# A change to a kernel

A Trainium2 kernel in raw Bass. Each change is traced through the code before it is run; then its result is given, and at the end why.

## The inputs

From the reference program:

~~~python
D_MODEL = 1024
BATCH = 1
SEQ = 256
DEPTH = 2
N_A = DEPTH // 2
N_B = DEPTH - N_A
D_FF = 2816
D_RNN = 1280
N_GATE_BLOCKS = 5
GATE_BW = D_RNN // N_GATE_BLOCKS
CONV_WIDTH = 4
LRU_C = 8.0
N_HEADS = 16
HEAD_DIM = D_MODEL // N_HEADS
DILATION_PAIRS = ((128, 1), (512, 4), (2048, 16))
N_GROUPS = len(DILATION_PAIRS)
DEEPNORM_ALPHA = float((2 * DEPTH) ** 0.25)
DEEPNORM_BETA = float((8 * DEPTH) ** -0.25)
LN_EPS = 1e-5
NEG_INF = -1e30
N_META = 16
CHUNK = 128
PAD = (-N_META) % CHUNK
RET_HEADS = 4
RET_DK = 48
RET_DV = 96
RET_QK = RET_HEADS * RET_DK
RET_W = RET_HEADS * RET_DV
POOL_WINDOWS = (2, 4, 8, 16)
POOL_GROUP = 64
POOL_W = len(POOL_WINDOWS) * POOL_GROUP
FOX_HEADS = 6
FOX_DH = 64
FOX_W = FOX_HEADS * FOX_DH
D_MIX = RET_W + POOL_W + FOX_W
IN_SPLITS = (RET_QK, RET_QK, RET_W, RET_W, POOL_W, FOX_W, FOX_W, FOX_W, FOX_HEADS)
D_IN = sum(IN_SPLITS)
D_FF_2 = -(-8 * D_MODEL // (3 * 256)) * 256
ROPE_BASE = 10000.0
NEG_INF_2 = -1e30
def setup_inputs(seed=0):
    out = dict(first_inputs(seed))
    for name, value in second_inputs(seed + 1).items():
        if name != "x":
            out[name + "_2"] = value
    return out
def setup_inputs(seed=0):
    import zlib
    import numpy as np
    out = dict(_drawn_inputs(seed))
    spreads = {}
    factors = {'rg_conv_b': 5.294,
     'rg_gate_b': 8.0,
     'ln_emb_g_2': 5.212,
     'ln_emb_b_2': 5.05,
     'ret_gn_g_2': 8.0,
     'ln1_g_2': 3.87,
     'ln1_b_2': 3.765,
     'ln2_g_2': 4.111,
     'ln2_b_2': 3.903}
    for name, (base, spread) in spreads.items():
        noise = np.random.default_rng([zlib.crc32(name.encode()), seed]).standard_normal(out[name].shape)
        drawn = base * np.exp(spread * noise) if base else spread * noise
        out[name] = __import__('jax').numpy.asarray(drawn.astype(out[name].dtype))
    for name, factor in factors.items():
        out[name] = (out[name] * factor).astype(out[name].dtype)
    return out
~~~

## The kernel

This version passes the check below. Parts that the changes do not touch are left out, as marked.

~~~python
import numpy as np
import concourse.bass as bass
from concourse import mybir
P = 128
D = 1024
KD = D // P
SEQ = 256
META = 16
TOK = SEQ + META
FF = 2816
KF = FF // P
HALF_F = KF // 2
# ... lines 13 to 20 left out
H_PARTS = ((0, 5), (5, 8), (8, 10))
# ... lines 22 to 29 left out
TOKEN_TILES = (slice(0, P), slice(P, SCORES))
# ... lines 31 to 56 left out
MIX_SLOT = {t: s for s, t in enumerate(MIX_ORDER)}
# ... lines 58 to 83 left out
class Stage:
    def __init__(self, name, chunks, tiles, units):
        self.name, self.chunks, self.tiles, self.units = name, chunks, tiles, units
        self.cols = tiles * P
        self.n0 = self.u0 = 0
def plan():
# ... lines 90 to 95 left out
        s += [Stage(f"mix{l}", WIN_TILES, KD, WIN_TILES), Stage(f"mixo{l}", KD, MIX_K, KD)] + ffn(4 + l)
    n, u = 0, SLOTS
    for st in s:
        st.n0, st.u0 = n, u
        n += st.chunks
        u += st.units
    for a, b in zip(s, s[1:]):
        a.next = b
    s[-1].next = None
    return s
def build(nc, x_in, meta_in, par_in, con_in, bias_in, con2_in, poolw_in, weights, out):
    fp32, fp32r = mybir.dt.float32, mybir.dt.float32r
    ALU, ACT = mybir.AluOpType, mybir.ActivationFunctionType
    AX = mybir.AxisListType
    stages = plan()
    by_name = {st.name: st for st in stages}
    first = -(-nc.sbuf_base // 32) * 32
    slab_bytes = nc.sbuf_usable_end - first - 64
    slab = nc.sbuf_tensor("slab", [P, slab_bytes // 4], fp32)
    slab.__enter__()
    cursor = [first]
    def place(name, free, dtype=fp32):
        t = nc.alloc_sbuf_tensor_at(name, [P, *free], dtype, offset=cursor[0])
        cursor[0] += -(-4 * int(np.prod(free)) // 32) * 32
        assert cursor[0] <= first + slab_bytes, name
        return t
    raw = [place(f"raw{i}", [CHUNK]) for i in range(SLOTS)]
    whi = [place(f"whi{i}", [CHUNK], fp32r) for i in range(SLOTS)]
    wlo = [place(f"wlo{i}", [CHUNK], fp32r) for i in range(SLOTS)]
    x_split = place("x_split", [2, KD, TOK], fp32r)
    x_hi, x_lo = x_split[:, 0], x_split[:, 1]
    ax = place("ax", [KD, TOK])
    r_at = cursor[0]
# ... lines 129 to 134 stand in the diff
    h_hi, h_lo = h_split[:, 0], h_split[:, 1]
    con = place("con", [3 * P])
    ident, ones_d, ones_head = con[:, 0:P], con[:, P:2 * P], con[:, 2 * P:3 * P]
    par = place("par", [N_PAR])
    ab = place("ab", [N_LN * KD])
    eps = place("eps", [1])
    sums = place("sums", [2, TOK])
    msq = place("msq", [3])
    var_t = place("var_t", [3])
    std_t = place("std_t", [3])
    rstd_t = place("rstd_t", [3])
    spare = place("spare", [1])
    frow = place("frow", [2, TOK])
    sgate = place("sgate", [2, TOK])
    prod = place("prod", [2, TOK])
    spc = place("spc", [KR])
    nspc = place("nspc", [KR])
    lser = place("lser", [5, KR])
    mix_at = cursor[0]
    uc = place("uc", [KR, SEQ])
    dec = place("dec", [KR, SEQ])
    tnh = place("tnh", [KR, SEQ])
    ybr = place("ybr", [KR, SEQ])
    cursor[0] = mix_at
    kT = place("kT", [KD, SEQ])
    v_tok = place("v_tok", [2, D])
    qT = place("qT", [2, GROUPS, SEQ])
    dist = place("dist", [GROUPS, SCORES])
    s_even = place("s_even", [2, GROUPS, SCORES])
# ... lines 164 to 169 left out
    cursor[0] = hhi_at + KD * TOK * 4
    s_odd = place("s_odd", [2, GROUPS, SCORES])
    assert cursor[0] <= hlo_at
    s_pair = (s_even, s_odd)
    cursor[0] = mix_at
# ... lines 175 to 180 left out
    cursor[0] = sq_at
    upad = place("upad", [2, CONV - 1 + SEQ])
    a2 = place("a2", [KR // 2, SEQ])
    cursor[0] = sq_at
    small = place("small", [2, 2, SEQ])
    whole = place("whole", [2, 2, SEQ])
    cursor[0] = sq_at
    osb = place("osb", [RET_HEADS, TOK])
    vf_at = cursor[0]
# ... lines 190 to 194 left out
    assert cursor[0] <= hhi_at
    cursor[0] = vf_at
    vr = place("vr", [3, TOK])
    cursor[0] = r_at
# ... lines 199 to 202 left out
    cursor[0] = hhi_at + MIX_K * TOK * 4
# ... lines 204 to 206 left out
    assert cursor[0] <= hlo_at
    cursor[0] = hlo_at + MIX_K * TOK * 4
    c_parts = place("c_parts", [TOK], fp32r)
    rot_in_at = cursor[0]
    rot_in = place("rot_in", [4, TOK])
    rtmp = place("rtmp", [2, TOK])
    rot_at = cursor[0]
    rot = place("rot", [4, TOK])
    assert cursor[0] <= hlo_at + KF * TOK * 4
    cursor[0] = rot_at
    sqh = place("sqh", [RET_HEADS, TOK])
    cursor[0] = rot_in_at
    vr_tok = place("vr_tok", [3, RET_HEADS * RET_DV])
    assert cursor[0] <= rot_at
# ... lines 221 to 223 left out
    def sem(name):
        s = nc.semaphore(name)
        sems.append(s)
        return s.__enter__()
    x_landed = [sem(f"x_landed{i}") for i in range(2)]
    par_landed = sem("par_landed")
    inputs_in = sem("inputs_in")
    zeros = sem("zeros")
    bias_landed = sem("bias_landed")
    con2_landed = sem("con2_landed")
    raw_landed = [sem(f"raw_landed{i}") for i in range(SLOTS)]
    w_hi_done = sem("w_hi_done")
    w_lo_done = sem("w_lo_done")
    chunk_used = sem("chunk_used")
    acc_free = sem("acc_free")
    x_hi_done = sem("x_hi_done")
    x_ready = sem("x_ready")
    ax_done = sem("ax_done")
    gate_done = sem("gate_done")
    small_out = sem("small_out")
    gate_whole = sem("gate_whole")
    up_whole = sem("up_whole")
    prod_done = sem("prod_done")
    half_added = sem("half_added")
    h_hi_done = sem("h_hi_done")
    h_ready = sem("h_ready")
    mean_done = sem("mean_done")
    shift_done = sem("shift_done")
    shifted = sem("shifted")
    ax_shifted = sem("ax_shifted")
# ... lines 254 to 260 stand in the diff
    var_ready = sem("var_ready")
    std_done = sem("std_done")
    rstd_done = sem("rstd_done")
    spread = sem("spread")
    xn_done = sem("xn_done")
    y_done = sem("y_done")
    out_landed = sem("out_landed")
    dve_step = sem("dve_step")
    act_step = sem("act_step")
    ser_e = sem("ser_e")
    spc_done = sem("spc_done")
    u_raw = sem("u_raw")
    pad_zero = sem("pad_zero")
    conv_done = sem("conv_done")
    u_hi_done = sem("u_hi_done")
    u_ready = sem("u_ready")
    tanh_done = sem("tanh_done")
    iu_done = sem("iu_done")
    dec_done = sem("dec_done")
    a2_done = sem("a2_done")
    v_arg = sem("v_arg")
    v_root = sem("v_root")
    gelu_done = sem("gelu_done")
    rg_prod = sem("rg_prod")
    rg_hi = sem("rg_hi")
    rg_ready = sem("rg_ready")
    vT_done = sem("vT_done")
    v_copied = sem("v_copied")
    round_scored = sem("round_scored")
    round_biased = sem("round_biased")
# ... lines 291 to 328 left out
    block = block_guard.__enter__()
# ... lines 330 to 343 left out
    def ahead(st, i, j):
        cols = st.cols
        if isinstance(i, int) and SLOTS * i + j + AHEAD >= st.chunks:
            if st.next is None:
                return None
            cols = st.next.cols
        return *at(st, i, j + AHEAD), cols
    def early_split(st, i, j):
        return (st.name == "o" or st.name.startswith("mixo")) and isinstance(i, int) and SLOTS * i + j < 2
# ... lines 353 to 355 left out
    norm_no = {name: n for n, (name, _, _) in enumerate(norms)}
    version, versions = {"start": 0}, 1
    for name, _, kind in norms:
# ... lines 359 to 361 left out
    tok0 = lambda T: TOK - T
    x_of = {}
    now = "start"
    for st in stages:
        x_of[st.name] = version[now]
        if st.name in norm_no:
            now = st.name if st.name in version else "emb"
    tokens = {st.name: SEQ if st.n0 < by_name["mix0"].n0 or st.n0 > by_name["mix1"].n0 else TOK for st in stages}
    h_at = lambda st: META if st.name == "mixo1" else 0
    token_starts = lambda T: [tok0(T) + min(t * P, T - P) for t in range(-(-T // P))]
    two_banks = lambda s: s % 2
    round_bank = lambda n, e: 2 + 2 * (n % 2) + e
    mix_evicted = lambda st, kind, n: st.u0 + MIX_SLOT[kind, n] + 1
# ... lines 375 to 377 left out
    carry = slice(LOGIT_ROW - HD, LOGIT_ROW - HD + LOGIT_ROWS)
    norm_stages = [x[0] for x in norms if x[0] != "emb"]
    behind_norm = {a.next.name for a in stages if a.name in norm_no and a.next}
    acc = lambda bank, T: ps[:, bank, 0:T]
    two_parts = lambda st: st.name[:-1] in ("in", "out") and tokens[st.name] == SEQ
    part = lambda bank, n: ps[:, bank, SEQ * n:SEQ * (n + 1)]
    halves_added = {f: sum(KD - 1 for g in range(f) if tokens[f"out{g}"] == SEQ) for f in range(6)}
    pairs_apart = {f: sum(KF for g in range(f) if tokens[f"in{g}"] == SEQ) for f in range(6)}
    h_base = [KF * f for f in range(6)]
    @block.sync
    def _(sp):
        def load(st, i, j, first=False):
            n, slot, _ = at(st, i, j)
            if not first:
                sp.wait_ge(w_lo_done, n - SLOTS + 1)
            sp.dma_start(raw[slot][:, 0:st.cols], weights[st.name][SLOTS * i + j]).then_inc(raw_landed[slot], 16)
        for st in stages:
            start = 0
            if st.n0 == 0:
                for j in range(SLOTS):
                    load(st, 0, j, first=True)
                    if j < 2:
                        half = slice(KD // 2 * j, KD // 2 * (j + 1))
                        sp.dma_start(r[:, half, META:TOK], x_in[:, half, :]).then_inc(x_landed[j], 16)
                    if j == 1:
                        sp.dma_start(par[:, :], par_in).then_inc(par_landed, 16)
                sp.dma_start(con[:, :], con_in).then_inc(inputs_in, 16)
                sp.dma_start(r[:, :, 0:META], meta_in).then_inc(inputs_in, 16)
                start = 1
            if st.name == "in1":
                sp.wait_ge(rg_ready, len(H_PARTS))
                sp.dma_start(dist[:, :, :], bias_in).then_inc(bias_landed, 16)
            if st.name == "in3":
                sp.wait_ge(at_ready, PAIRS)
                for j in range(SLOTS):
                    load(st, 0, j)
                    part = slice(N_B * j // SLOTS, N_B * (j + 1) // SLOTS)
                    sp.dma_start(con2[:, part], con2_in[:, part]).then_inc(con2_landed, 16)
                sp.dma_start(poolw[:, :, :, ], poolw_in).then_inc(con2_landed, 16)
                start = 1
            full = st.chunks // SLOTS
            if full - start > 1:
                with sp.Fori(start, full) as i:
                    for j in range(SLOTS):
                        load(st, i, j)
            else:
                full = start
            for s in range(SLOTS * full, st.chunks):
                load(st, s // SLOTS, s % SLOTS)
        for k in range(KD):
            sp.wait_ge(y_done, KD + k + 1)
            sp.dma_start(out[:, k, :], r[:, k, META:TOK]).then_inc(out_landed, 16)
        sp.wait_ge(out_landed, 16 * KD)
    @block.tensor
    def _(pe):
        def products(slot, tile, hi, lo, bank, T, start, stop, rows=P):
            w = slice(tile * P, (tile + 1) * P)
# ... lines 435 to 437 left out
        def wide_products(slot, tile, split, bank, start, stop):
            w = slice(tile * P, (tile + 1) * P)
            nc.tensor.matmul(ps[:, bank, :], whi[slot][:, w], split, start=start, stop=False)
            return nc.tensor.matmul(part(bank, 0), wlo[slot][:, w], split[:, 0], start=False, stop=stop)
        def x_tile(k, T):
            return x_hi[:, k, tok0(T):TOK], x_lo[:, k, tok0(T):TOK]
        def x_products(st, slot, k, bank):
            T = tokens[st.name]
            if two_parts(st):
                return wide_products(slot, k, x_split[:, :, k, tok0(T):TOK], bank, k == 0, k == KD - 1)
            return products(slot, k, *x_tile(k, T), bank, T, k == 0, k == KD - 1)
        def from_x(st, i, j, bank, behind, arriving=False):
            n, slot, _ = at(st, i, j)
# ... lines 451 to 465 left out
        def all_from_x(st, behind):
            pe.wait_ge(acc_free, st.u0)
            if st.n0:
                first_chunks(st)
            else:
                for j in range(FIRST):
                    from_x(st, 0, j, j, st.u0, arriving=True)
# ... lines 473 to 475 left out
        def from_h(st, i, j, tiles, ready=None, begun=None):
            first = isinstance(i, int) and i == 0
            todo = [k for k in range(tiles) if not (begun and first and k in begun[j])]
            if len(todo) == tiles:
                pe.wait_ge(acc_free, SLOTS * i + (st.u0 + j - 3))
                pe.wait_ge(w_lo_done, at(st, i, j)[0] + 1)
            for n, k in enumerate(todo):
                if ready and j == 0 and first:
# ... lines 484 to 487 left out
        def h_products(st, i, j, k, start, stop):
            T = tokens[st.name]
            t = slice(h_at(st), h_at(st) + T)
            rows = RET_DV if st.name.startswith("mixo") and k < RET_HEADS else P
            return products(at(st, i, j)[1], k, h_hi[0:rows, k, t], h_lo[0:rows, k, t], j, T, start, stop, rows)
        def begin(st, j, k, first=0):
            if k == first:
                pe.wait_ge(acc_free, st.u0)
                pe.wait_ge(w_lo_done, st.n0 + j + 1)
            h_products(st, 0, j, k, k == first, False)
        def keep_warm(count):
            for _ in range(count):
                nc.tensor.matmul(acc(7, SEQ), h_hi[:, 0, 0:P], h_hi[:, 0, 0:SEQ], start=True, stop=True)
        def shift(st, i, j):
            if isinstance(i, int) and i == 0 and j == (2 if st.chunks == 2 * KD else 1):
                T = tokens[st.name]
                pe.wait_ge(inputs_in, 32)
                pe.wait_ge(acc_free, st.u0 + 1)
                nc.tensor.matmul(acc(7, T), ones_d, r[:, 0, tok0(T):TOK], start=True, stop=True).then_inc(shift_done, 1)
        def ffn(f):
            st = by_name[f"in{f}"]
            all_from_x(st, lambda i, j: 2 * i + (st.u0 + j // 2 - 1))
            so = by_name[f"out{f}"]
            T = tokens[so.name]
            def half(i, j):
                n, slot, _ = at(so, i, j)
                if j % 2 == 0:
                    pe.wait_ge(acc_free, 2 * i + (so.u0 + j // 2 - 1))
                pe.wait_ge(w_lo_done, n + 1)
                for t in range(HALF_F):
# ... lines 518 to 520 left out
                    if two_parts(so) and not (isinstance(i, int) and 4 * i + j >= so.chunks - 2):
# ... lines 522 to 527 left out
        def layer_norm(name):
            n = norm_no[name]
            T = norms[n][1]
            t = slice(tok0(T), TOK)
            starts = token_starts(T)
            started = []
            def means(tile, first=False, last=False):
                return nc.tensor.matmul(acc(4, T), ones_d, tile[:, t], start=first, stop=last)
            def token_means(tile, col, last=False):
                for m, c in enumerate(starts):
# ... lines 538 to 541 left out
            if name == "emb":
# ... lines 543 to 548 left out
                ins = token_means(sums[:, 1, :], 4, True)
            else:
                pe.wait_ge(sums_done, norm_stages.index(name) + 1)
                means(sums[:, 0, :], first=True)
                token_means(sums[:, 0, :], 0)
                token_means(sums[:, 1, :], 4)
                pe.wait_ge(acc_free, by_name[name].u0 + by_name[name].units)
                means(r[:, KD - 1, :], last=True).then_inc(mean_done, 1)
                token_means(r[:, KD - 1, :], 0)
                pe.wait_ge(sq_done, KD * (n + 1))
                ins = token_means(sq[:, KD - 1, :], 4, True)
            ins.then_inc(stat_done, 1)
            keep_warm(6)
            pe.wait_ge(rstd_done, n + 1)
            for m, c in enumerate(starts):
# ... lines 564 to 567 left out
        def recurrent():
            st, so = by_name["rg"], by_name["rg_out"]
            pe.wait_ge(acc_free, st.u0)
            first_chunks(st)
            dense = [s for s, (kind, _) in enumerate(RG_ORDER) if kind != "gate"]
            for s in range(FIRST, st.chunks):
                kind, b = RG_ORDER[s]
                i, j = s // SLOTS, s % SLOTS
                if kind != "gate":
                    c = dense.index(s)
                    from_x(st, i, j, c % 4, st.u0 + (dense[c - 4] + 1 if c >= 4 else 0))
                    continue
                n, slot, _ = at(st, i, j)
                pe.wait_ge(w_lo_done, n + 1)
                if b:
                    pe.wait_ge(acc_free, st.u0 + RG_ORDER.index(("gate", b - 1)) + 1)
# ... lines 584 to 594 left out
            def ready(k):
                for n, (first, _) in enumerate(H_PARTS):
                    if k == first:
                        pe.wait_ge(rg_ready, n + 1)
            steps(pe, so.chunks, lambda i, j: from_h(so, i, j, KR, ready=ready, begun=(early, early, (), ())))
        def keys_values():
            st = by_name["kv"]
            all_from_x(st, lambda i, j: SLOTS * i + (st.u0 + j - 3))
            pe.wait_ge(acc_free, st.u0 + st.units)
            for t in range(2):
                for m in range(KD):
                    last = nc.tensor.transpose(ps[:, 4 + 2 * t + m // 4, (m % 4) * P:(m % 4 + 1) * P],
                                               sq[:, m, t * P:(t + 1) * P], ident)
            last.then_inc(vT_done, 1)
        def attention():
            st = by_name["q"]
            pe.wait_ge(acc_free, st.u0)
            pe.wait_ge(v_copied, 4)
            def query(s):
                if s == 0:
                    first_chunks(st)
                if s >= FIRST:
                    from_x(st, s // SLOTS, s % SLOTS, two_banks(s), st.u0 + s - 1)
            def scores(n):
                hp, g = n // GROUPS, n % GROUPS
                pe.wait_ge(acc_free, st.u0 + n + 1)
                if n >= 2:
                    pe.wait_ge(round_biased, n - 1)
                for queries, keys in ((slice(0, P), slice(0, P)), (slice(P, SEQ), slice(0, SEQ))):
                    for e in range(2):
                        rows = slice(HD * e, HD * (e + 1))
# ... lines 626 to 649 left out
            so = by_name["o"]
# ... lines 651 to 680 left out
        def hybrid(l):
            st = by_name[f"mix{l}"]
            pe.wait_ge(acc_free, st.u0)
            pe.wait_ge(con2_landed, 16 * (SLOTS + 1))
            f0 = FOX_HEADS * l
            def tile(s):
                if s == 0:
                    first_chunks(st)
                if s >= FIRST:
                    from_x(st, s // SLOTS, s % SLOTS, mix_bank(s), st.u0 + max(0, s - (3 if s < 6 else 1)))
            def token_tiles(t):
                return slice(QT_AT[t], QT_AT[t] + QT[t])
            def fox_scores(pair):
# ... lines 694 to 708 left out
                for q in range(3):
                    for h in heads:
                        rows = slice(HD * (h % 2), HD * (h % 2 + 1))
                        nc.tensor.matmul(out(h, q), qf[rows, pair, token_tiles(q)], kf[rows, pair, 0:FOX_COLS[q]],
                                         start=q != 1, stop=False, skip_group_check=True)
                for q in range(3):
                    for h in heads:
                        rows = slice(HD * (h % 2), HD * (h % 2 + 1))
# ... lines 717 to 757 left out
            def ret_scores():
                pe.wait_ge(rot_done, 4 * (l + 1))
                for k in range(3):
                    for half in range(2):
                        for h in range(RET_HEADS):
                            rows = slice(32 * h, 32 * h + 32)
# ... lines 764 to 768 left out
            def ret_values(h):
# ... lines 770 to 772 left out
                by_values(o, vr_tok, slice(RET_DV * h, RET_DV * (h + 1)), decayed(h)).then_inc(ret_o, 1)
# ... lines 774 to 833 left out
            so = by_name[f"mixo{l}"]
# ... lines 835 to 838 left out
                    pe.wait_ge(pool_ready, 2 * l + k - RET_HEADS + 1)
                else:
                    pe.wait_ge(at_ready, PAIRS + 3 * l + k - (RET_HEADS + 2) + 1)
            for n, k in enumerate(BEGIN_ORDER):
                if n == 2:
                    fox_values(2)
                ready(k)
                for j in range(2):
                    begin(so, j, k, BEGIN_ORDER[0])
            early = BEGIN_ORDER
            steps(pe, so.chunks, lambda i, j: from_h(so, i, j, MIX_K, ready=ready, begun=(early, early, (), ())))
        pe.wait_ge(zeros, 1)
        for _ in range(8):
            nc.tensor.matmul(acc(7, SEQ), sums[:, 0, 0:P], sums[:, 0, 0:SEQ], start=True, stop=True)
        ffn(0)
        layer_norm("out0")
        recurrent()
        layer_norm("rg_out")
        ffn(1)
        layer_norm("out1")
        keys_values()
        ffn(2)
        layer_norm("out2")
        attention()
        layer_norm("o")
        ffn(3)
        layer_norm("out3")
        layer_norm("emb")
        for l in range(LAYERS_2):
            hybrid(l)
# ... lines 869 to 896 stand in the diff
        def link(ins):
            own[0] += 1
            ins.then_inc(act_step, 1)
            act.wait_ge(act_step, own[0])
        def round_chunk(n, slot, rnd, cols, count=1):
            act.wait_ge(raw_landed[slot], 16 * rnd + 16)
            if not isinstance(n, int) or n >= SLOTS:
                act.wait_ge(chunk_used, n - SLOTS + 1)
            nc.scalar.activation(whi[slot][:, 0:cols], raw[slot][:, 0:cols], ACT.Copy).then_inc(w_hi_done, count)
        def next_chunk(st, i, j, count=1):
            a = ahead(st, i, j)
            if a:
                round_chunk(*a, count)
        def round_ahead(st, i, j, count=1):
            if early_split(st, i, j):
                return
            if st.name in behind_norm and isinstance(i, int) and i == 0:
                if j < 2:
                    next_chunk(st, i, j + 2)
                n, t = last_norm
                for k in range((0, 0, 2, 5)[j], (0, 2, 5, KD)[j]):
                    nc.scalar.activation(ax[:, k, t], r[:, k, t], ACT.Identity, scale=ALPHA,
                                         bias=ab[:, KD * n + k:KD * n + k + 1]).then_inc(ax_done, 1)
            else:
                next_chunk(st, i, j, count)
        last_norm = []
        def before_norm(st):
            nc.scalar.activation(spare[:, :], eps[:, :], ACT.Sqrt)
            if st.next:
                round_chunk(*ahead(st.next, 0, 0))
# ... lines 927 to 940 left out
        def ffn(f):
            st = by_name[f"in{f}"]
            T = tokens[st.name]
# ... lines 944 to 946 left out
            def step(i, j):
                round_ahead(st, i, j)
                if f == 0 and isinstance(i, int) and i and j % 2:
                    first_ax(j // 2)
                if two_parts(st):
                    b = j // 2
                    if j == 2 or (j == 0 and not (isinstance(i, int) and i == 0)):
# ... lines 954 to 956 left out
                    if j % 2:
                        act.wait_ge(gate_whole, 2 * i + (pairs_apart[f] + b + 1))
                        nc.scalar.activation(sgate[:, b, 0:T], whole[:, b, 0, :], ACT.Silu).then_inc(gate_done, 1)
                elif j % 2 == 0:
                    act.wait_ge(chunk_used, SLOTS * i + (st.n0 + j + 1))
                    act.wait_ge(acc_free, 2 * i + (st.u0 + j // 2 - 1))
                    nc.scalar.activation(sgate[:, j // 2, 0:T], acc(j, T), ACT.Silu).then_inc(gate_done, 1)
            steps(act, st.chunks, step, start=1)
            if two_parts(st):
                round_product(st.chunks // SLOTS, -1)
            so = by_name[f"out{f}"]
            def out_step(i, j):
                round_ahead(so, i, j)
                if j % 2:
                    if isinstance(i, int) and SLOTS * i + j == so.chunks - 1:
                        before_norm(so)
                    square(so, 2 * i, j // 2)
            steps(act, so.chunks, out_step, start=1)
        def square(st, i, j):
            T = tokens[st.name]
            t = slice(tok0(T), TOK)
            if isinstance(i, int) and i + j == 0:
                return
            if isinstance(i, int) and i + j == 1:
                act.wait_ge(shifted, norm_stages.index(st.name) + 1)
                nc.scalar.activation(sq[:, 0, t], r[:, 0, t], ACT.Square).then_inc(sq_done, 1)
            act.wait_ge(acc_free, i + (st.u0 + j + 1))
            nc.scalar.activation(sq[:, i + j, t], r[:, i + j, t], ACT.Square).then_inc(sq_done, 1)
        def squares(st):
# ... lines 986 to 995 stand in the diff
            n = norm_no[name]
            _, T, kind = norms[n]
            t = slice(tok0(T), TOK)
            nt = len(token_starts(T))
            if name == "emb":
                for k in range(KD):
                    act.wait_ge(xc_done, 4 * n + k // 2 + 1)
                    nc.scalar.activation(sq[:, k, :], r[:, k, :], ACT.Square).then_inc(sq_done, 1)
            act.wait_ge(stat_done, n + 1)
            if name == "emb":
                nc.scalar.activation(std_t[:, 0:nt], ps[:, 5, 4:4 + nt], ACT.Sqrt, bias=eps[:, 0:1]).then_inc(std_done, 1)
            else:
                ns = norm_stages.index(name)
                nc.scalar.activation(msq[:, 0:nt], ps[:, 5, 0:nt], ACT.Square).then_inc(msq_done, 1)
                act.wait_ge(var_ready, ns + 1)
                nc.scalar.activation(std_t[:, 0:nt], var_t[:, 0:nt], ACT.Sqrt, bias=eps[:, 0:1]).then_inc(std_done, 1)
            nxt = None if name == "out3" else by_name["out3" if name == "emb" else name].next
            if nxt:
                round_chunk(*ahead(nxt, 0, 1))
            b = lambda k: par[:, C_B + KD * n + k:C_B + KD * n + k + 1]
            for k in range(KD):
                act.wait_ge(xn_done, KD * n + k + 1)
                if kind == "x":
                    nc.scalar.activation(x_hi[:, k, t], r[:, k, t], ACT.Identity, bias=b(k)).then_inc(x_hi_done, 1)
                else:
                    nc.scalar.activation(r[:, k, t], r[:, k, t], ACT.Identity, bias=b(k)).then_inc(y_done, 1)
            last_norm[:] = n, t
        def recurrent():
            st = by_name["rg"]
# ... lines 1025 to 1038 left out
            def root(half):
                c = slice(5 * half, 5 * half + 5)
                act.wait_ge(v_arg, half + 1)
                nc.scalar.activation(tnh[:, c, :], tnh[:, c, :], ACT.Sqrt).then_inc(v_root, 1)
            def gelu(part):
                first, end = H_PARTS[part]
                act.wait_ge(acc_free, st.u0 + RG_ORDER.index(("y", end - 1)) + 1)
                nc.scalar.activation(ybr[:, first:end, :], ybr[:, first:end, :], ACT.Gelu_apprx_tanh).then_inc(gelu_done, 1)
            def round_result(part):
                first, end = H_PARTS[part]
                act.wait_ge(rg_prod, part + 1)
                nc.scalar.activation(h_hi[:, first:end, 0:SEQ], dec[:, first:end, :], ACT.Copy).then_inc(rg_hi, 1)
            act.wait_ge(pad_zero, 1)
            for s, (kind, m) in enumerate(RG_ORDER):
# ... lines 1053 to 1057 left out
                if s and RG_ORDER[s - 1][0] == "gate":
                    b = RG_ORDER[s - 1][1]
                    act.wait_ge(spc_done, 1)
                    act.wait_ge(acc_free, st.u0 + s)
# ... lines 1062 to 1096 left out
            squares(by_name["rg_out"])
        def keys_values():
            st = by_name["kv"]
            for s in range(2 * KD):
                round_ahead(st, s // SLOTS, s % SLOTS)
                act.wait_ge(chunk_used, st.n0 + s + 1)
                dst = kT[:, s, :] if s < KD else sq[:, s - KD, 0:SEQ]
# ... lines 1104 to 1109 left out
        def attention():
            st = by_name["q"]
# ... lines 1112 to 1118 left out
            def exps(a):
# ... lines 1120 to 1122 left out
                for t, cols in enumerate(TOKEN_TILES):
# ... lines 1124 to 1136 left out
            for s in range(Q_TILES + 7):
# ... lines 1138 to 1149 left out
                if s in (Q_TILES + 3, Q_TILES + 5):
                    next_chunk(by_name["o"], 0, (s - Q_TILES) // 2 - 1)
                if s < Q_TILES:
                    query_tile(s)
            squares(by_name["o"])
        def hybrid(l):
            st = by_name[f"mix{l}"]
            f0 = FOX_HEADS * l
            lr = slice(LOGIT_ROW, LOGIT_ROW + LOGIT_ROWS)
# ... lines 1159 to 1186 left out
            def exps(h):
# ... lines 1188 to 1191 left out
                for q, (c, n, m) in enumerate(zip(FOX_AT, FOX_COLS, QT)):
# ... lines 1193 to 1195 left out
            def copy_transposed(h):
# ... lines 1197 to 1199 left out
                for k in range(3):
                    c = slice(KEY_AT[k], KEY_AT[k] + KEY_COLS[k])
# ... lines 1202 to 1212 left out
            hd = slice(0, RET_DV)
# ... lines 1214 to 1217 left out
            for s in range(WIN_TILES):
# ... lines 1219 to 1223 left out
                if s == 11:
                    for n, h in enumerate(RET_ORDER):
# ... lines 1226 to 1262 left out
            next_chunk(by_name[f"mixo{l}"], 0, 0)
            round_output(2)
            next_chunk(by_name[f"mixo{l}"], 0, 1)
            squares(by_name[f"mixo{l}"])
# ... lines 1267 to 1286 left out
    @block.vector
    def _(dve):
        own = [0]
        def link(ins):
            own[0] += 1
            ins.then_inc(dve_step, 1)
            dve.wait_ge(dve_step, own[0])
        V = nc.vector
        f = lambda ap: ap.bitcast(fp32)
        def rest_of_chunk(n, slot, rnd, cols):
            dve.wait_ge(w_hi_done, n + 1)
            V.tensor_tensor(wlo[slot][:, 0:cols], raw[slot][:, 0:cols], f(whi[slot][:, 0:cols]),
                            ALU.subtract).then_inc(w_lo_done, 1)
        def rest_ahead(st, i, j):
            if early_split(st, i, j):
                return
            if st.name in behind_norm and isinstance(i, int) and i == 0:
# ... lines 1304 to 1306 left out
            a = ahead(st, i, j)
            if a:
                rest_of_chunk(*a)
        def log1p(part, e, s, s2, p):
            if part == 0:
                link(V.tensor_scalar(s, e, 2.0, None, ALU.add))
# ... lines 1313 to 1317 left out
            else:
                for odd in ((15, 13), (11, 9), (7, 5), (3,))[part - 2]:
                    link(V.scalar_tensor_tensor(p, p, 1.0 / odd, s2, ALU.add, ALU.mult))
        def start():
            V.memset(sums[:, :, :], 0.0).then_inc(zeros, 1)
            link(V.memset(eps[:, :], LN_EPS))
            dve.sem_inc(acc_free, SLOTS)
            rest_of_chunk(0, 0, 0, stages[0].cols)
            for k in range(KD):
# ... lines 1327 to 1329 left out
                if k == 1:
                    rest_of_chunk(1, 1, 0, stages[0].cols)
        def parameters(part):
# ... lines 1333 to 1336 left out
            if part == 3:
                link(V.scalar_tensor_tensor(s, p, 1.0, s, ALU.add, ALU.mult))
                link(V.tensor_scalar(s2, par[:, C_LAM:C_LAM + KR], -1.0, 0.0, ALU.mult, ALU.max))
                link(V.scalar_tensor_tensor(s, s, 2.0, s2, ALU.mult, ALU.add))
                link(V.tensor_scalar(nspc[:, :], s, -8.0, None, ALU.mult))
                V.tensor_scalar(spc[:, :], s, 8.0, None, ALU.mult).then_inc(spc_done, 1)
        def ffn(fn):
            st = by_name[f"in{fn}"]
            T = tokens[st.name]
# ... lines 1346 to 1350 left out
            def step(i, j):
                rest_ahead(st, i, j)
                if fn == 0 and isinstance(i, int) and i:
                    parameters(j)
                if two_parts(st):
                    b = j // 2
                    if j == 2 or (j == 0 and not (isinstance(i, int) and i == 0)):
                        rest_of_product(i, b - 1)
                    dve.wait_ge(small_out, SLOTS * i + (2 * pairs_apart[fn] + j + 1))
                    ins = V.tensor_tensor(whole[:, b, j % 2, :], part(j, 0), small[:, b, j % 2, :], ALU.add)
# ... lines 1361 to 1364 left out
                    dve.wait_ge(acc_free, 2 * i + (st.u0 + b + 1))
                    dve.wait_ge(gate_done, 2 * i + (KF * fn + b + 1))
                    V.tensor_tensor(prod[:, b, 0:T], sgate[:, b, 0:T], whole[:, b, 1, :], ALU.mult).then_inc(prod_done, 1)
                elif j % 2:
                    b = j // 2
                    p = 2 * i + b
                    dve.wait_ge(chunk_used, SLOTS * i + (st.n0 + j + 1))
                    dve.wait_ge(gate_done, 2 * i + (KF * fn + b + 1))
                    V.tensor_tensor(prod[:, b, 0:T], sgate[:, b, 0:T], acc(j, T), ALU.mult).then_inc(acc_free, 1)
                    dve.wait_ge(acc_free, 2 * i + (st.u0 + b + 1))
                    V.tensor_copy(h_hi[:, p, 0:T], prod[:, b, 0:T]).then_inc(h_hi_done, 1)
                    dve.wait_ge(h_hi_done, 2 * i + (h0 + b + 1))
                    V.tensor_tensor(h_lo[:, p, 0:T], prod[:, b, 0:T], f(h_hi[:, p, 0:T]),
                                    ALU.subtract).then_inc(h_ready, 1)
            steps(dve, st.chunks, step, start=1)
            if two_parts(st):
                rest_of_product(st.chunks // SLOTS, -1)
            so = by_name[f"out{fn}"]
            def out_step(i, j):
                rest_ahead(so, i, j)
                if j % 2:
                    add_tile(so, 2 * i, j // 2, j // 2, SLOTS * i + (so.n0 + j + 1), 0.5 if fn < 4 else 1.0)
            steps(dve, so.chunks, out_step, start=1)
        def add_tile(st, i, j, bank, chunks_used, scale):
            T = tokens[st.name]
            t = slice(tok0(T), TOK)
            m = i + j
            first = isinstance(i, int) and m == 0
            last = isinstance(i, int) and m == KD - 1
            def less_shift(tile, signal):
                return V.scalar_tensor_tensor(tile, acc(7, T), float(-KD), tile, ALU.mult, ALU.add).then_inc(signal, 1)
            if first:
                dve.wait_ge(ax_done, KD * (x_of[st.name] + 1))
            if isinstance(i, int) and m == 1:
                dve.wait_ge(shift_done, norm_stages.index(st.name) + 1)
                less_shift(r[:, 0, t], shifted)
# ... lines 1401 to 1414 stand in the diff
                add_tile(st, SLOTS * i, j, j, SLOTS * i + (st.n0 + j + 1), 1.0)
            steps(dve, st.chunks, step)
        def layer_norm(name):
            n = norm_no[name]
            _, T, kind = norms[n]
            t = slice(tok0(T), TOK)
            nt = len(token_starts(T))
            def centre(k):
                mean = acc(4, T).unsqueeze(1).broadcast_to([P, 2, T])
                V.tensor_tensor(r[:, k:k + 2, t], r[:, k:k + 2, t], mean, ALU.subtract).then_inc(xc_done, 1)
            dve.wait_ge(mean_done, n + 1)
            if name == "emb":
                for k in range(0, KD, 2):
                    centre(k)
                for k in range(2, KD, 2):
                    dve.wait_ge(sq_done, KD * n + k + 2)
                    link(V.tensor_tensor(sq[:, 0:2, :], sq[:, 0:2, :], sq[:, k:k + 2, :], ALU.add))
                V.tensor_tensor(sums[:, 1, :], sq[:, 0, :], sq[:, 1, :], ALU.add).then_inc(emb_squares, 1)
            else:
                centre(0)
                ns = norm_stages.index(name)
                dve.wait_ge(msq_done, ns + 1)
                V.tensor_tensor(var_t[:, 0:nt], ps[:, 5, 4:4 + nt], msq[:, 0:nt], ALU.subtract).then_inc(var_ready, 1)
            dve.wait_ge(std_done, n + 1)
            V.reciprocal(rstd_t[:, 0:nt], std_t[:, 0:nt]).then_inc(rstd_done, 1)
            if name != "emb":
                centre(2)
                centre(4)
            dve.wait_ge(spread, n + 1)
            dve.wait_ge(xc_done, 4 * n + 3)
            v = version.get(name, 0)
            for k in range(KD + 1):
# ... lines 1447 to 1453 left out
                if k and kind == "x":
                    c = C_B + KD * n + k - 1
                    dve.wait_ge(x_hi_done, KD * v + k)
                    V.scalar_tensor_tensor(x_lo[:, k - 1, t], r[:, k - 1, t], par[:, c:c + 1], f(x_hi[:, k - 1, t]),
                                           ALU.add, ALU.subtract).then_inc(x_ready, 1)
            if name != "out3":
                nxt = by_name["out3" if name == "emb" else name].next
                if nxt:
                    rest_of_chunk(*ahead(nxt, 0, 1))
        def recurrent():
            st = by_name["rg"]
# ... lines 1465 to 1468 left out
            def convolve(m):
                dve.wait_ge(u_raw, m + 1)
                dve.wait_ge(acc_free, st.u0 + RG_ORDER.index(("u", m)) + 1)
                for j in range(CONV - 1):
                    ins = V.scalar_tensor_tensor(uc[:, m, :], upad[:, m % 2, j:j + SEQ],
                                                 par[:, C_CW + j * KR + m:C_CW + j * KR + m + 1], uc[:, m, :], ALU.mult, ALU.add)
# ... lines 1475 to 1477 left out
            def gate_input(b):
                dve.wait_ge(acc_free, st.u0 + RG_ORDER.index(("gate", b)) + 1)
                c = slice(2 * b, 2 * b + 2)
                V.tensor_tensor(uc[:, c, :], uc[:, c, :], ybr[:, c, :], ALU.mult).then_inc(iu_done, 1)
            def root_argument(half):
                c = slice(5 * half, 5 * half + 5)
                dve.wait_ge(a2_done, half + 1)
                V.scalar_tensor_tensor(tnh[:, c, :], a2[:, :, :], 1.0, tnh[:, c, :], ALU.add, ALU.mult).then_inc(v_arg, 1)
            def scan(half):
                c = slice(5 * half, 5 * half + 5)
                dve.wait_ge(v_root, half + 1)
                link(V.tensor_tensor(uc[:, c, :], uc[:, c, :], tnh[:, c, :], ALU.mult))
                for m in range(5 * half, 5 * half + 5):
                    V.tensor_tensor_scan(tnh[:, m, :], dec[:, m, :], uc[:, m, :], 0.0, ALU.mult, ALU.add).then_inc(dve_step, 1)
                    own[0] += 1
            def product(part):
                c = slice(*H_PARTS[part])
                dve.wait_ge(dve_step, own[0])
                dve.wait_ge(gelu_done, part + 1)
                V.tensor_tensor(dec[:, c, :], tnh[:, c, :], ybr[:, c, :], ALU.mult).then_inc(rg_prod, 1)
            def rest_of_result(part):
                first, end = H_PARTS[part]
                dve.wait_ge(rg_hi, part + 1)
                V.tensor_tensor(h_lo[:, first:end, 0:SEQ], dec[:, first:end, :], f(h_hi[:, first:end, 0:SEQ]),
                                ALU.subtract).then_inc(rg_ready, 1)
            for s, (kind, m) in enumerate(RG_ORDER):
                if (kind, m) in RG_VECTOR:
                    n, slot, rnd, cols = ahead(st, s // SLOTS, s % SLOTS)
# ... lines 1506 to 1533 left out
            add_to_ax(by_name["rg_out"])
        def keys_values():
            st = by_name["kv"]
            steps(dve, st.chunks, lambda i, j: rest_ahead(st, i, j), start=1)
        def attention():
            st = by_name["q"]
            def rest(s):
                rest_ahead(st, s // SLOTS, s % SLOTS)
            def bias_max(n):
# ... lines 1543 to 1547 left out
                for e in range(2):
                    for t, cols in enumerate(TOKEN_TILES):
                        ins = V.tensor_tensor_reduce(s_pair[b][:, e, g, cols], ps[:, round_bank(n, e), cols], dist[:, g, cols],
                                                     -head_slope(2 * hp + e), 3e38, ALU.add, ALU.min, nmax_g[:, b, e, t, g:g + 1])
# ... lines 1552 to 1555 left out
            def sum_groups(a):
# ... lines 1557 to 1561 left out
                link(V.tensor_tensor(s[:, e, 1, :], s[:, e, 1, :], s[:, e, 2, :], ALU.add))
                for t, cols in enumerate(TOKEN_TILES):
                    ins = V.tensor_tensor_reduce(s[:, e, 0, cols], s[:, e, 0, cols], s[:, e, 1, cols], rden[:, b, e, t:t + 1], 0.0,
                                                 ALU.add, ALU.add, total[:, b, e, t:t + 1])
# ... lines 1566 to 1570 left out
            for s in range(Q_TILES + 7):
# ... lines 1572 to 1581 left out
                if s in (Q_TILES + 3, Q_TILES + 5):
                    rest_of_chunk(*ahead(by_name["o"], 0, (s - Q_TILES) // 2 - 1))
            add_to_ax(by_name["o"])
        def hybrid(l):
            st = by_name[f"mix{l}"]
            f0 = FOX_HEADS * l
            lr = slice(LOGIT_ROW, LOGIT_ROW + LOGIT_ROWS)
# ... lines 1589 to 1591 left out
            def cumulative_logits(part):
# ... lines 1593 to 1598 left out
                if part == 7:
                    link(V.tensor_copy(c_parts[lr, :], frow[lr, 1, :]))
                    link(V.scalar_tensor_tensor(c_parts[lr, :], f(c_parts[lr, :]), con2[lr, B_LO:B_LO + 1], frow[lr, 1, :],
                                                ALU.mult, ALU.add))
                    V.tensor_copy(c_parts[carry, :], f(c_parts[lr, :])).then_inc(c_done, 1)
                    return
                link(V.scalar_tensor_tensor(s, p, 1.0, s, ALU.add, ALU.mult))
                link(V.tensor_scalar(s2, sgate[lr, 0, :], 0.0, None, ALU.min))
                link(V.scalar_tensor_tensor(s, s, -2.0, s2, ALU.mult, ALU.add))
                link(V.tensor_tensor_scan(frow[lr, 1, :], con2[lr, B_ONE:B_ONE + TOK], s, 0.0, ALU.mult, ALU.add))
            def mask_max(h):
# ... lines 1610 to 1617 left out
                for q, at in enumerate(((bank, 0), (bank, FOX_AT[1]), (bank + 1, 0))):
                    c, n, m = FOX_AT[q], FOX_COLS[q], QT[q]
                    ins = V.tensor_tensor_reduce(s_fox[0:m, h % 3, c:c + n], ps[0:m, at[0], at[1]:at[1] + n],
                                                 con2[0:m, B_MASK + c:B_MASK + c + n], -1.0, 3e38, ALU.add, ALU.min,
# ... lines 1622 to 1624 left out
                dve.sem_inc(nmax_done, 1)
            def normalise(h):
# ... lines 1627 to 1629 left out
                for q, (c, n, m) in enumerate(zip(FOX_AT, FOX_COLS, QT)):
# ... lines 1631 to 1637 left out
            def rotate(which):
# ... lines 1639 to 1641 left out
                for half, (p, q, op) in enumerate(((cos, sin, ALU.subtract), (sin, cos, ALU.add))):
# ... lines 1643 to 1647 left out
            def pool(part):
                dve.wait_ge(acc_free, mix_evicted(st, "pool", 1))
                end = POOL_PAD + TOK
                both = slice(0, 2)
                tok = slice(POOL_PAD, end)
# ... lines 1653 to 1657 left out
                link(V.tensor_tensor(w_a[:, both, 1:end], up[:, both, 1:end], up[:, both, 0:end - 1], ALU.add))
                link(V.tensor_tensor(w_b[:, both, 3:end], w_a[:, both, 3:end], w_a[:, both, 1:end - 2], ALU.add))
                link(V.tensor_tensor(w_a[:, 1, 7:end], w_b[:, 1, 7:end], w_b[:, 1, 3:end - 4], ALU.add))
                link(V.tensor_tensor(w_b[:, 1, 15:end], w_a[:, 1, 15:end], w_a[:, 1, 7:end - 8], ALU.add))
                half = P // 2
                for m in range(2):
                    V.tensor_copy(w_b[0:half, m, tok], w_a[0:half, m, tok]).then_inc(dve_step, 1)
                    own[0] += 1
                dve.wait_ge(dve_step, own[0])
            def decay(h):
# ... lines 1668 to 1670 left out
                for k in range(3):
                    at = slice(KEY_AT[k], KEY_AT[k] + KEY_COLS[k])
# ... lines 1673 to 1675 left out
            hd = slice(0, RET_DV)
            def centre_values():
                dve.wait_ge(vt2_done, 2 * l + 1)
                by_head = lambda tile: tile.rearrange("p (h d) -> p h d", h=RET_HEADS)
                for t in range(3):
                    ins = V.tensor_reduce(v_sum[0:QT[t], t, :], by_head(ps[0:QT[t], 2 + t, 0:FOX_W]), AX.X, ALU.add, negate=True)
                link(ins)
                for t in range(3):
                    n = QT[t]
                    less = v_sum[0:n, t, :].unsqueeze(2).broadcast_to([n, RET_HEADS, RET_DV])
                    ins = V.scalar_tensor_tensor(by_head(vr_tok[0:n, t, :]), less, 1.0 / RET_DV, by_head(ps[0:n, 2 + t, 0:FOX_W]),
                                                 ALU.mult, ALU.add)
# ... lines 1688 to 1772 left out
            rest_of_chunk(*ahead(by_name[f"mixo{l}"], 0, 0))
            rest_of_output(2)
            rest_of_chunk(*ahead(by_name[f"mixo{l}"], 0, 1))
            add_to_ax(by_name[f"mixo{l}"])
# ... lines 1777 to 1801 left out
def constants():
# ... lines 1803 to 1810 left out
    for g, (window, dilation) in enumerate(DILATIONS):
# ... lines 1812 to 1818 left out
    for h in range(FOX_HEADS):
        for row in (LOGIT_ROW, LOGIT_ROW - HD):
            c2[[row + h, row + FOX_HEADS + h], B_SEL + h * P:B_SEL + (h + 1) * P] = -1.0
# ... lines 1822 to 1840 left out
    for n, w in enumerate(POOL_WINDOWS):
        rows = slice(64 * (n % 2), 64 * (n % 2) + 64)
# ... lines 1843 to 1874 left out
def kernel(**inputs):
# ... lines 1876 to 1915 left out
    for l in range(LAYERS_2):
        for n in range(len(POOL_WINDOWS)):
            s = slice(64 * (n % 2), 64 * (n % 2) + 64)
# ... lines 1919 to 1933 left out
~~~

## The check

Each version is built for the chip and then run in the instruction-level simulator with its race detector on. The run must end, and the outputs must be finite and agree with the reference within bounds. A version can fail by a data race, a semaphore race, a deadlock, NaN or inf, wrong values, a read of memory that it has not written, or a refusal by the build. The simulator fills memory that was never written with NaN and refuses most reads of bytes that still belong to an earlier tile.

## Change 1, to the kernel above

~~~diff
--- before.py
+++ after.py
@@ -129,6 +129,8 @@
     r = place("r", [KD, TOK])
     sq_at = cursor[0]
     sq = place("sq", [KD, TOK])
+    r_sq = nc.alloc_sbuf_tensor_at("r_sq", [P, 2, KD, TOK], fp32, offset=r_at)
+    assert sq_at == r_at + 4 * KD * TOK
     hhi_at = cursor[0]
     hlo_at = hhi_at + KF * TOK * 4
     h_split = place("h_split", [2, KF, TOK], fp32r)
@@ -254,7 +256,6 @@
     xc_done = sem("xc_done")
     emb_squares = sem("emb_squares")
     sums_done = sem("sums_done")
-    pool_step = sem("pool_step")
     stat_done = sem("stat_done")
     msq_done = sem("msq_done")
     sq_done = sem("sq_done")
@@ -869,28 +870,6 @@
             layer_norm(f"mixo{l}")
             ffn(4 + l)
             layer_norm(f"out{4 + l}")
-    @block.gpsimd
-    def _(pool):
-        own = [0]
-        def add(row, t, a, b):
-            own[0] += 1
-            if own[0] > 2:
-                pool.wait_ge(pool_step, own[0] - 2)
-            nc.gpsimd.tensor_tensor(sums[:, row, t], a, b, ALU.add).then_inc(pool_step, 1)
-        for ns, name in enumerate(norm_stages):
-            st, T = by_name[name], tokens[name]
-            t = slice(tok0(T), TOK)
-            n = norm_no[name]
-            if n:
-                pool.wait_ge(stat_done, n)
-            pool.wait_ge(shifted, ns + 1)
-            for m in range(1, KD - 1):
-                pool.wait_ge(acc_free, st.u0 + m + 1)
-                add(0, t, r[:, 0, t] if m == 1 else sums[:, 0, t], r[:, m, t])
-                pool.wait_ge(sq_done, KD * n + m + 1)
-                add(1, t, sq[:, 0, t] if m == 1 else sums[:, 1, t], sq[:, m, t])
-            pool.wait_ge(pool_step, own[0])
-            pool.sem_inc(sums_done, 1)
     @block.scalar
     def _(act):
         own = [0]
@@ -986,10 +965,10 @@
             def step(i, j):
                 m = SLOTS * i + j
                 round_ahead(st, i, j)
+                if m:
+                    square(st, 0, m - 1)
                 if m == st.chunks - 1:
                     before_norm(st)
-                if m:
-                    square(st, 0, m - 1)
             steps(act, st.chunks, step)
             square(st, 0, st.chunks - 1)
         def layer_norm(name):
@@ -1401,14 +1380,22 @@
             if not first:
                 less_shift(ax[:, m, t], ax_shifted)
                 dve.wait_ge(ax_shifted, i + ((KD - 1) * norm_stages.index(st.name) + j))
-            if last and st.next:
-                rest_of_chunk(*ahead(st.next, 0, 0))
+            if not first and not (isinstance(i, int) and m == 1):
+                dve.wait_ge(sq_done, i + (KD * norm_no[st.name] + j))
+                ins = V.tensor_tensor(sums[:, :, t], sums[:, :, t], r_sq[:, :, i + (j - 1), t], ALU.add)
+                if last:
+                    ins.then_inc(sums_done, 1)
             dve.wait_ge(chunk_used, chunks_used)
             if two_parts(st) and not last:
                 fn = int(st.name[-1])
                 V.scalar_tensor_tensor(ax[:, m, t], part(bank, 1), scale, ax[:, m, t], ALU.mult, ALU.add).then_inc(half_added, 1)
                 dve.wait_ge(half_added, i + (halves_added[fn] + j + 1))
             V.scalar_tensor_tensor(r[:, m, t], acc(bank, T), scale, ax[:, m, t], ALU.mult, ALU.add).then_inc(acc_free, 1)
+            if isinstance(i, int) and m == 1:
+                dve.wait_ge(sq_done, KD * norm_no[st.name] + 1)
+                V.tensor_copy(sums[:, :, t], r_sq[:, :, 0, t])
+            if last and st.next:
+                rest_of_chunk(*ahead(st.next, 0, 0))
         def add_to_ax(st):
             def step(i, j):
                 rest_ahead(st, i, j)
~~~

### Trace

1. Hunks in order.
 - Allocation: `r_sq`, [P, 2, KD, TOK] fp32 at `r_at`, aliasing `r` and `sq`, plus an assert.
 - Semaphores: `pool_step` goes.
 - Gpsimd block: the `sums` accumulation goes, with its waits on `stat_done`, `shifted`, `acc_free`, `sq_done`, `pool_step` and its `sums_done` increment.
 - Scalar `squares`: `square(st, 0, m - 1)` now precedes `before_norm`.
 - Vector `add_tile`: adds into `sums` for m = 2..7, a copy at m = 1, `sums_done` at m = 7, and `rest_of_chunk` moved to the end.

2. Alias. `r` is 8 × 272 × 4 = 8704 bytes per partition, 272 × 32, so `place` adds no padding and `sq_at` = `r_at` + 8704. The assert holds. `r_sq[:, 0, k]` is `r[:, k]`, and `r_sq[:, 1, k]` starts 8704 bytes further, at `sq[:, k]`. No space is added.

3. Operands. `sums[:, :, t]` and `r_sq[:, :, k, t]` are both [P, 2, T], fp32, SBUF, starting at partition 0. The Trainium skill's hang condition for two SBUF inputs needs different start quadrants, which these lack. For a loop register the index is `i + (j - 1)`; with `2 * i` passed from the loop and j = 0, the first looped trip i = 1 gives 2 + (0 - 1) = 1, in bounds. The index form matches `r[:, m, t]` with a constant offset.

4. Is the sum the same? The old block summed tiles 0..6. The new code copies tile 0 at m = 1, then adds tile m - 1 at m = 2 (tile 1), m = 4 (tile 3), m = 7 (tile 6). That is 0..6 again. PE still adds tile 7 through `means(r[:, KD - 1, :], last=True)` and `sq[:, KD - 1, :]`. The values agree.

5. Is each tile ready? At step m the wait is `sq_done` >= KD·n + m, so ACT has done squares 0..m-1; "emb" also adds eight, so KD·n is the right base. Square m-1 waited for `acc_free` u0 + m, the increment on the DVE write of `r[m-1]`; both halves of the `r_sq` read are therefore complete. Tile 0: `less_shift(r[:, 0, t], shifted)` precedes ACT's wait on `shifted` and square 0, and the copy waits KD·n + 1. Ready.

6. Consecutive updates of `sums` on the vector queue need a completion wait, since the Trainium skill says the vector drain does not make a same-engine read-after-write safe. After the copy at m = 1, step m = 2 issues `less_shift(ax[:, m, t], ax_shifted)` and waits `ax_shifted` >= 7·ns + 2. That is met only by the instruction just issued, which is behind the copy in a strict FIFO. The same occurs between m = 6 and m = 7, at 7·ns + 7. Each add therefore starts after the preceding update finished. The `ax_shifted` wait closes it.

7. Does ACT overwrite `sq` under a read? At step m ≥ 2, square m needs `acc_free` u0 + m + 1, which DVE signals after the add in its queue. At m = 1 the copy follows the `r[1]` write, so ACT may write `sq[1]` meanwhile; the copy reads `r[0]` and `sq[0]` only. `r` is next changed by `centre`, behind on DVE and ordered after many waits. Later users of `sq` on ACT, such as `small`, follow `xn_done` signals from that norm. Nothing overlaps.

8. Does `sums` get overwritten while PE reads it? The removed `pool.wait_ge(stat_done, n)` covered that. DVE's own `layer_norm` waits `std_done` n + 1, signalled by ACT after `stat_done` n + 1, which sits on PE's last statistics matmul. PE matmuls complete in program order, so earlier `sums` reads are over before the next copy. The "emb" write of `sums[:, 1, :]` also follows out3's `std_done`. The start-up matmuls read `sums` before any PE chunk that `chunk_used` counts. No hazard is left there.

9. PE's read: `sums_done` >= ns + 1 is now met by the m = 7 add, one per norm stage, single incrementing engine. Earlier adds had completed by step 6. The initial `zeros` memset is likewise far behind in the queue.

10. Deadlock is the main suspicion, because DVE now waits on ACT inside each step. FFN output, m = 1: ACT at (0, 3) does `round_ahead`, then square 0, square 1. DVE reaches the copy after `rest_ahead` at (0, 2) and (0, 3), both of which wait `w_hi_done` from those very roundings, so ACT is already past them. Square 0 needs only `shifted`. A middle trip, m = 4, needs square 3, issued at ACT's preceding odd step, needing `acc_free` u0 + 4, already given.

11. FFN last: m = 7 needs square 6, issued at ACT's odd step before the one with `before_norm(so)`. So `before_norm`'s `round_chunk` cannot hold it. DVE's moved `rest_of_chunk` waits for that rounding afterwards, and PE's layer norm does not need the low part.

12. `add_to_ax` stages: square 0 is issued at ACT's m = 2, after `round_ahead` for j = 2, while DVE sits at m = 1 and has not run `rest_ahead` for 2. The value of `AHEAD` is left out; `start` and the norm code splitting chunks in pairs suggest 2. Then the rounding needs chunk n0 + 4: its load waits `w_lo_done` n0 + 1, and `chunk_used` n0 + 1. With 3 it would be n0 + 2 for both. DVE has written `r[1]`, so chunks n0 and n0 + 1 are split and used. Either value passes.

13. Same stages, m = 7: square 6 is issued at ACT's m = 7. DVE's `rest_ahead` for 7 has already waited for that rounding. In the old order `before_norm` came first; now square 6 precedes it, so the new DVE wait does not depend on the next stage's load that `before_norm` rounds. Square 7 comes after the loop and needs only `acc_free` from DVE's m = 7. There is no cycle.

14. Removed names: `pool_step` has no other printed use; the lines after 1777 are left out. `sums_done` remains declared. An absent gpsimd body removes only work whose waits went with it.

15. Weighing: no fault found. The riskiest new access is the in-place add on `sums`, closed by `dve.wait_ge(ax_shifted, i + ((KD - 1) * norm_stages.index(st.name) + j))`; next is the m = 1 copy's wait on ACT, which step 12 clears. The forecast is that the version passes, with a small residue for the register-indexed `r_sq` slice and unseen lines.

Verdict before the run: it passes the check (chance of passing: 85 in 100).

### Result

The version read memory that it had not written, or went out of bounds.

~~~text
RuntimeError: Attempt to read data for sbuf tensor r_sq_65 (id: 23) accessed memory that's potentially conflicting with
  - r_63 (line 118, 
~~~

## Trying a fix

The message refuses a read through `r_sq_65` (id 23) because its bytes conflict with `r_63`, whose line 118 is the allocation inside `place`; the text is cut after that. The change allocates `r_sq` as a third tensor over `r` and `sq`. Nothing writes through it: `add_tile` writes `r[:, m, t]`, ACT writes `sq`, and then `V.tensor_copy(sums[:, :, t], r_sq[:, :, 0, t])` reads both halves. Addresses and waits are right, but the bytes belong to the tensors that wrote them. The added `alloc_sbuf_tensor_at` line sets it off. A repair must give writers and readers one tensor. Making `r` and `sq` slices of one placed `r_sq`, as `x_hi` and `x_lo` are of `x_split`, mends both the copy and the later `tensor_tensor` reads at once.

~~~diff
--- before.py
+++ after.py
@@ -127,9 +127,7 @@
     ax = place("ax", [KD, TOK])
     r_at = cursor[0]
-    r = place("r", [KD, TOK])
-    sq_at = cursor[0]
-    sq = place("sq", [KD, TOK])
-    r_sq = nc.alloc_sbuf_tensor_at("r_sq", [P, 2, KD, TOK], fp32, offset=r_at)
-    assert sq_at == r_at + 4 * KD * TOK
+    r_sq = place("r_sq", [2, KD, TOK])
+    r, sq = r_sq[:, 0], r_sq[:, 1]
+    sq_at = r_at + 4 * KD * TOK
     hhi_at = cursor[0]
     hlo_at = hhi_at + KF * TOK * 4
~~~

Every write of `r` or `sq` now goes through the tensor that the two-half reads name. The space stays 17408 bytes, and `sq_at` and `hhi_at` keep their values. `h_hi` and `h_lo` already show such slices working with register indices and overlaid tiles. Left-out uses of `r` or `sq` may need a tensor rather than a slice, and a check by whole span could meet an overlay. The waits on `sq_done` and `ax_shifted` appear sound, so passing is likely. Chance of passing: 85 in 100.

The patched version passed the check.

The run confirms that with `r` and `sq` as slices of one placed `r_sq` the read is accepted, and that the waits around the `sums` updates hold in the simulator; the patched version was not run on a chip. Addresses, instructions and waits stay as they were, so the patch changes only which tensor owns the bytes and quiets the check. It takes back the added `alloc_sbuf_tensor_at` line and its assert, and no other part of the change. No other printed place needs mending.

## Why change 1 failed

The deciding rule comes from the check's text: most reads of bytes that still belong to an earlier tile are refused, even where the addresses are the intended ones. Before the change, the gpsimd block read `r[:, m, t]` and `sq[:, m, t]` in separate adds, each under the name it was written by.

A chip should not be harmed: an operand there is a start address with steps and counts, as the Trainium skill's SBUF page states, and the offsets agree. Not run on a chip.

The trace in hindsight. Step 2 has its addresses right but fell short. It showed that `r_sq[:, 0, k]` is `r[:, k]` by address and stopped at "No space is added"; it assumed that equal bytes make an equal tensor. It never asked who writes under the name `r_sq`. Other overlays in the kernel, such as `osb` over `sq_at`, reuse bytes after `cursor[0] = sq_at`; those printed, such as `upad` and `small`, serve as separate buffers and not as a view of live data under a second name.

Step 5 called the tiles ready from the ordering of writes to `r` and `sq`, which is true of the bytes and beside the point for the checker. Step 15 was wrong to find no fault and forecast a pass: it ranked the add on `sums` as riskiest, and left for `r_sq` only a residue about the register index. The ordering found in steps 6 to 13 is consistent with the patched version, which changes only the allocation and passes.

To carry over. When a change allocates a second tensor over live buffers to read them, check that the bytes are written under that same tensor; in this simulator matching addresses are not enough, while writes and reads through slices of one tensor do not meet this refusal.
